# A change to a kernel

A Trainium2 kernel in Tile. Each change is traced through the code before it is run; then its result is given, and at the end why.

## The inputs

From the reference program:

~~~python
D_MODEL = 1024
BATCH = 1
SEQ = 512
DEPTH = 2
N_A = DEPTH // 2
N_B = DEPTH - N_A
MEM_LEN = 256
MEM_HEADS = 4
MEM_DH = D_MODEL // (2 * MEM_HEADS)
MEM_WIDTH = MEM_HEADS * MEM_DH
GLA_HEADS = 4
GLA_DV = D_MODEL // (2 * GLA_HEADS)
GLA_DK = GLA_DV // 2
GLA_QK = GLA_HEADS * GLA_DK
GLA_V = GLA_HEADS * GLA_DV
GLA_RANK = 16
GLA_TAU = 16.0
GLA_CHUNK = 64
NSA_HEADS = 8
NSA_GROUPS = 2
NSA_HPG = NSA_HEADS // NSA_GROUPS
NSA_DH = D_MODEL // (2 * NSA_HEADS)
NSA_WIDTH = NSA_HEADS * NSA_DH
KV_WIDTH = NSA_GROUPS * NSA_DH
CMP_BLOCK = 32
CMP_STRIDE = 16
CMP_HIDDEN = 256
SEL_BLOCK = 64
SEL_TOPN = 16
WINDOW = 512
Q_BLOCK = 128
FFN_DIM = ((8 * D_MODEL // 3 + 127) // 128) * 128
CONV_WIDTH = 3
EPS = 1e-6
A_PROJ = 2 * GLA_QK + 2 * GLA_V + GLA_RANK + MEM_WIDTH
B_PROJ = NSA_WIDTH + 3 * NSA_HEADS + MEM_WIDTH
SHARED_KV_PROJ = 6 * KV_WIDTH
F32 = jnp.float32
DEPTH_2 = 1
D_MIX = D_MODEL
SC_WIDTH = D_MIX // 4
SC_GROUPS = 4
SC_KERNEL = 3
GDN_WIDTH = D_MIX // 2
def setup_inputs(seed=0):
    out = dict(first_inputs(seed))
    for name, value in second_inputs(seed + 1).items():
        if name != "x":
            out[name + "_2"] = value
    return out
def setup_inputs(seed=0):
    import zlib
    import numpy as np
    out = dict(_drawn_inputs(seed))
    spreads = {}
    factors = {'g_mem': 8.0,
     'conv_b': 6.011,
     'a_b_alpha': 8.0,
     'a_g_head': 4.194,
     'g_kv': 8.0,
     'pe_k': 8.0,
     'w_norm_mix_2': 2.681,
     'w_gdn_norm_2': 28.567,
     'w_norm_ffn_2': 12.223,
     'w_norm_final_2': 7.743,
     'g_ffn': 3.217,
     'pe_v': 8.0}
    for name, (base, spread) in spreads.items():
        noise = np.random.default_rng([zlib.crc32(name.encode()), seed]).standard_normal(out[name].shape)
        drawn = base * np.exp(spread * noise) if base else spread * noise
        out[name] = __import__('jax').numpy.asarray(drawn.astype(out[name].dtype))
    for name, factor in factors.items():
        out[name] = (out[name] * factor).astype(out[name].dtype)
    return out
~~~

## The kernel

This version passes the check below. Parts that the changes do not touch are left out, as marked.

~~~python
import math
from contextlib import contextmanager
import numpy as np
import concourse.bacc as bacc
import concourse.bass as bass
import concourse.tile as tile
from concourse import mybir
from concourse.bass_utils import run_bass_kernel_spmd
F32 = mybir.dt.float32
F32R = mybir.dt.float32r
AF = mybir.ActivationFunctionType
ALU = mybir.AluOpType
AX = mybir.AxisListType
PSUM = bass.MemoryType.PSUM
P = 128
T = 512
D = 1024
KC = 8
FF = 2816
NJ = FF // P
EPS = 1e-6
CHUNKS = ((0, 6), (6, 12), (12, 17), (17, 22))
NEG = -1.0e30
def unit_list():
    u = []
    full = tuple(range(KC))
    def f(key, src, l, cols):
        u.append((key, src, l, full, cols, P))
    def t(key, src, l, cols):
        u.append((key + (0,), src, l, (0, 1, 2, 3), cols, len(cols)))
        u.append((key + (1,), src, l, (4, 5, 6, 7), cols, len(cols)))
# ... lines 32 to 83 left out
def unit_map():
    m, off = {}, 0
    for key, src, l, kcs, cols, width in unit_list():
        m[key] = (off, len(kcs), width)
        off += P * len(kcs) * width
    return m, off
VEC = (("gmix", 16), ("gffn", 16), ("gmem", 16), ("gkv", 8), ("gfin", 8), ("wn2", 8), ("wf2", 8),
       ("wfin2", 8), ("cw", 132), ("cb", 44), ("fc2", 132), ("sconv", 6), ("gconv", 48),
       ("ghead", 1), ("gdnn", 1), ("pek", 16), ("pev", 16), ("alog", 16), ("dtb", 16))
CST = (("ident", 128), ("masks", 1024), ("tri", 128), ("strict", 128), ("nlow", 128),
       ("nones", 128), ("negm", 128))
CPH = (("mlev", 1152), ("alibi", 512), ("cdist", 128), ("qsc", 4))
SMALL = (("walpha", 256), ("wck2", 128), ("wcv2", 128))
def offsets(spec):
    m, o = {}, 0
    for n, w in spec:
        m[n] = (o, w)
        o += w
    return m, o
def constants():
# ... lines 104 to 106 left out
    masks = np.zeros((P, 8, P))
    mlev = np.zeros((P, 9, P))
    for l in range(7):
        h = 64 >> l
        blk, up = i // (2 * h), (i // h) % 2
        masks[:, l] = (blk[:, None] == blk[None, :]) & (up[:, None] == 0) & (up[None, :] == 1)
        mid = blk * 2 * h + h
        a = i[:, None]
        hi = (a >= mid[None, :]) & (a <= i[None, :]) & (up[None, :] == 1)
        lo = (a > i[None, :]) & (a < mid[None, :]) & (up[None, :] == 0)
        mlev[:, l] = (hi | lo) / 16.0
    masks[:, 7] = np.eye(P)
    mlev[:, 7] = (i[:, None] <= i[None, :]) / 16.0
    mlev[:, 8] = (i[:, None] > i[None, :]) / 16.0
    c["masks"], c["mlev"] = masks.reshape(P, -1), mlev.reshape(P, -1)
    c["tri"] = i[:, None] <= i[None, :]
    c["strict"] = i[:, None] < i[None, :]
# ... lines 124 to 134 left out
    c["qsc"] = 0.125 * 2.0 ** (np.arange(4)[None, :] + 4 * (i[:, None] >= 64) + 1.0)
    cat = lambda spec: np.concatenate([np.asarray(c[n], np.float32).reshape(P, w) for n, w in spec], axis=1)
    return cat(CST), cat(CPH)
def layout(inp):
# ... lines 139 to 142 left out
    wp = np.zeros(total, np.float32)
    for key, src, l, kcs, cols, width in unit_list():
        w = x[src] if l is None else x[src][l]
        off = m[key][0]
        v = wp[off:off + P * len(kcs) * width].reshape(P, len(kcs), width)
        v[:, :, :len(cols)] = w.reshape(-1, P, w.shape[-1])[list(kcs)][:, :, cols].transpose(1, 0, 2)
    col = lambda a: np.asarray(a, np.float32).reshape(-1, P).T
    rep = lambda a: np.broadcast_to(np.tile(np.asarray(a, np.float32).reshape(-1), 4)[None, :], (P, 16))
    pe = lambda a: a.reshape(16, P).T
    vec = {"gmix": col(x["g_mix"]), "gffn": col(x["g_ffn"]), "gmem": col(x["g_mem"]), "gkv": col(x["g_kv"]),
# ... lines 153 to 156 left out
           "pev": pe(x["pe_v"]), "alog": rep(x["gdn_a_log_2"]), "dtb": rep(x["gdn_dt_bias_2"])}
    vec = np.concatenate([vec[n].reshape(P, w) for n, w in VEC], axis=1)
    wal = np.zeros((P, 256), np.float32)
    wal[:16] = x["a_w_alpha"][0]
    wal[16] = x["a_b_alpha"][0]
    w2 = lambda a: a.reshape(2, P, 64).transpose(1, 0, 2).reshape(P, P)
    small = np.concatenate([wal, w2(x["w_ck2"]), w2(x["w_cv2"])], axis=1)
    ck = lambda a: a.reshape(4, 4, P, 256).transpose(0, 2, 1, 3).reshape(4, P, 1024)
    wc1 = np.stack([ck(x["w_ck1"]), ck(x["w_cv1"])])
# ... lines 166 to 169 left out
    return {k: np.ascontiguousarray(v, dtype=np.float32) for k, v in out.items()}
class Net:
    def __init__(self, tc, ins, out):
        self.tc, self.nc, self.ins, self.out = tc, tc.nc, ins, out
        nc = self.nc
        self.V, self.A, self.G, self.PE = nc.vector, nc.scalar, nc.gpsimd, nc.tensor
        self.umap = unit_map()[0]
        self.voff, self.nv = offsets(VEC)
        self.coff, self.ncst = offsets(CST)
        self.n = 0
        self.flip = 0
        pool = lambda name, bufs, **k: tc.tile_pool(name=name, bufs=bufs, **k)
        self.pools = (pool("keep", 1), pool("wpool", 3), pool("xr", 16), pool("tiny", 6))
        self.stag, self.ptag = "s", "aux"
    def __enter__(self):
        self.keep, self.wpool, self.xr, self.tiny = [p.__enter__() for p in self.pools]
        return self
    def __exit__(self, *a):
        for p in reversed(self.pools):
            p.__exit__(*a)
    @contextmanager
    def phase(self, name, sbuf, psum):
        self.sbufs, self.pbufs = sbuf, psum
        with self.tc.tile_pool(name=name + "_s", bufs=1, reuse_waits="tile") as self.scr, \
                self.tc.tile_pool(name=name + "_p", bufs=1, space=PSUM, reuse_waits="tile") as self.ps:
            yield
    @contextmanager
    def stream(self, stag, ptag):
        old = self.stag, self.ptag
        self.stag, self.ptag = stag, ptag
        yield
        self.stag, self.ptag = old
    def on(self, stag, ptag, gen):
        it = iter(gen)
        while True:
            with self.stream(stag, ptag):
                try:
                    next(it)
                except StopIteration as e:
                    return e.value
            yield
    def name(self, s):
        self.n += 1
        return f"{s}{self.n}"
    def s(self, shape=(P, T), tag=None, bufs=None):
        tag = tag or self.stag
        return self.scr.tile(list(shape), F32, tag=tag, name=self.name(tag), bufs=bufs or self.sbufs[tag])
    def r(self, shape=(P, T), tag=None, bufs=None):
        return self.s(shape, tag, bufs).bitcast(F32R)
    def xsplit(self, src, gain):
        h = self.xr.tile([P, T], F32R, tag="xr", name=self.name("xh"))
        l = self.xr.tile([P, T], F32R, tag="xr", name=self.name("xl"))
        return self.split(src, gain, pair=(h, l))
    def t(self, shape, tag="t", bufs=None):
        tag = self.stag + tag
        return self.tiny.tile(list(shape), F32, tag=tag, name=self.name(tag), bufs=bufs)
    def p(self, shape=(P, T), tag=None):
        tag = tag or self.ptag
        return self.ps.tile(list(shape), F32, tag=tag, name=self.name(tag), bufs=self.pbufs[tag])
    def mm(self):
        return self.p(tag="mm")
    def v(self, name, i=0, n=1):
        o = self.voff[name][0] + i
        return self.vec[:, o:o + n]
    def c(self, name):
        o, w = self.coff[name]
        return self.cst[:, o:o + w]
    def phase_const(self, name):
        o, w = offsets(CPH)[0][name]
        t = self.s((P, w), "c_" + name, 1)
        self.nc.sync.dma_start(out=t, in_=self.ins["cph"][:, o:o + w])
        return t
    def setup(self):
        nc, sync = self.nc, self.nc.sync
        self.x = [self.keep.tile([P, T], F32, name=f"x{k}") for k in range(KC)]
        self.vec = self.keep.tile([P, self.nv], F32, name="vec")
        self.small = self.keep.tile([P, 512], F32, name="small")
        self.cst = self.keep.tile([P, self.ncst], F32, name="cst")
        sync.dma_start(out=self.vec, in_=self.ins["vec"])
        for k in range(KC):
            (sync if k % 2 else nc.scalar).dma_start(out=self.x[k], in_=self.ins["xT"][k])
        self.A.dma_start(out=self.cst, in_=self.ins["cst"])
        self.A.dma_start(out=self.small, in_=self.ins["small"])
        self.ident = self.c("ident")
        self.masks = self.c("masks").rearrange("p (l t) -> p l t", l=8)
        self.ones = self.keep.tile([P, 1], F32, name="ones")
        self.G.memset(self.ones, 1.0)
    def weights(self, *key):
        off, nk, width = self.umap[key]
        n = nk * width
        raw = self.wpool.tile([P, 1024], F32, tag="raw", name=self.name("raw"), bufs=4)
        hi = self.wpool.tile([P, 1024], F32R, tag="whi", name=self.name("whi"), bufs=3)
        lo = self.wpool.tile([P, 1024], F32R, tag="wlo", name=self.name("wlo"), bufs=3)
        self.nc.sync.dma_start(out=raw[:, :n], in_=self.ins["wp"][off:off + P * n].rearrange("(p n) -> p n", p=P))
        self.A.activation(out=hi[:, :n], in_=raw[:, :n], func=AF.Copy)
        self.V.tensor_tensor(out=lo[:, :n], in0=raw[:, :n], in1=hi[:, :n].bitcast(F32), op=ALU.subtract)
        view = lambda t: t[:, :n].rearrange("p (k w) -> p k w", k=nk)
        return view(hi), view(lo)
    def acc3(self, out, wh, wl, xh, xl, first, last):
        mm = self.PE.matmul
        mm(out=out, lhsT=wh, rhs=xh, start=first, stop=False)
        mm(out=out, lhsT=wh, rhs=xl, start=False, stop=False)
        mm(out=out, lhsT=wl, rhs=xh, start=False, stop=last)
    def proj(self, key, xs, n=T):
        wh, wl = self.weights(*key)
        ps = self.mm()
        nk = wh.shape[1]
        for k in range(nk):
            self.acc3(ps[:, :n], wh[:, k], wl[:, k], xs[k][0], xs[k][1], k == 0, k == nk - 1)
        return ps
    def proj_tok(self, key, xs, nt):
        ps = [self.p((P, 2, 256), tag="mm") for _ in range(nt // 2)]
# ... lines 282 to 295 left out
    def split(self, src, gain=None, n=T, lo_eng=None, pair=None):
        h, l = pair or (self.r()[:, :n], self.r()[:, :n])
        if gain is None:
            self.A.activation(out=h, in_=src, func=AF.Copy)
            (lo_eng or self.V).tensor_tensor(out=l, in0=src, in1=h.bitcast(F32), op=ALU.subtract)
        else:
            self.A.activation(out=h, in_=src, func=AF.Copy, scale=gain)
            self.V.scalar_tensor_tensor(out=l, in0=src, scalar=gain, in1=h.bitcast(F32), op0=ALU.mult,
                                        op1=ALU.subtract)
        return h, l
    def table(self):
        self.tc.keep_in_program_order(self.nc.scalar.preload_act_table_set("natural_log_exp_and_others"))
    def sigmoid(self, out, src):
        self.A.activation(out=out, in_=src, func=AF.Abs)
        self.A.activation(out=out, in_=out, func=AF.Exp, scale=-1.0)
        self.A.activation(out=out, in_=out, func=AF.Ln, bias=1.0)
        self.V.scalar_tensor_tensor(out=out, in0=src, scalar=0.0, in1=out, op0=ALU.min, op1=ALU.subtract)
        self.A.activation(out=out, in_=out, func=AF.Exp)
    def silu(self, x, eng=None):
        g = self.s(x.shape)
        self.sigmoid(g, x)
        (eng or self.V).tensor_tensor(out=x, in0=x, in1=g, op=ALU.mult)
    def rsqrt(self, src, shape, scale, eps):
        v, y, w = self.t(shape, "rs_v"), self.t(shape, "rs_y"), self.t(shape, "rs_w")
        self.V.tensor_scalar(out=v, in0=src, scalar1=scale, scalar2=eps, op0=ALU.mult, op1=ALU.add)
        self.A.activation(out=w, in_=v, func=AF.Ln)
        self.A.activation(out=y, in_=w, func=AF.Exp, scale=-0.5)
        self.V.tensor_tensor(out=w, in0=y, in1=y, op=ALU.mult)
        self.V.tensor_tensor(out=w, in0=w, in1=v, op=ALU.mult)
        self.V.tensor_scalar(out=w, in0=w, scalar1=-0.5, scalar2=1.5, op0=ALU.mult, op1=ALU.add)
        o = self.t(shape, "rs_o", bufs=8)
        self.V.tensor_tensor(out=o, in0=y, in1=w, op=ALU.mult)
        return o
    def bcast(self, cols, ps=None):
        ps = self.p() if ps is None else ps
        for t, c in enumerate(cols):
            self.PE.transpose(ps[:, t * P:(t + 1) * P], c.to_broadcast([P, P]), self.ident)
        return ps
    def square_sum(self, tiles, scales=None, n=T, adds=None):
        acc = None
# ... lines 336 to 347 left out
    def col_sum(self, acc, n=T):
        ps = self.p()
        for t in range(n // P):
            self.PE.matmul(out=ps[:, t:t + 1], lhsT=acc[:, t * P:(t + 1) * P], rhs=self.ones, start=True, stop=True)
        return ps[:, :n // P]
    def rstd(self, acc, n=T):
        return self.rsqrt(self.col_sum(acc, n), [P, n // P], 1.0 / D, EPS)
    def spread(self, rs, n=T):
        ps = self.bcast([rs[:, t:t + 1] for t in range(n // P)])
        R = self.s()[:, :n]
        self.V.tensor_copy(R, ps[:, :n])
        return R
    def row_rstd(self, sqs, scale, eps):
        n = len(sqs)
        ps = self.p()
        for i, q in enumerate(sqs):
            for t in range(4):
                self.PE.matmul(out=ps[:, t * n + i:t * n + i + 1], lhsT=q[:, t * P:(t + 1) * P], rhs=self.ones,
                               start=True, stop=True)
        return self.rsqrt(ps[:, :4 * n], [P, 4 * n], scale, eps)
    def stack(self, src, g, n=T):
        a, b = slice(64 * g, 64 * g + 64), slice(64 - 64 * g, 128 - 64 * g)
        o = self.r()[:, :n]
        self.A.activation(out=o[a], in_=src[a], func=AF.Copy)
        self.V.tensor_tensor(out=o[b], in0=src[a], in1=o[a].bitcast(F32), op=ALU.subtract)
        return o
    def twice(self, src, g, h, l):
        a, b = slice(64 * g, 64 * g + 64), slice(64 - 64 * g, 128 - 64 * g)
        self.A.activation(out=h[a], in_=src[a], func=AF.Copy)
        self.V.tensor_tensor(out=l[a], in0=src[a], in1=h[a].bitcast(F32), op=ALU.subtract)
        self.A.activation(out=h[b], in_=src[a], func=AF.Copy)
        self.V.tensor_copy(l[b], l[a].bitcast(F32))
    def mem_kv(self, l):
        M = 256
        xs = []
        acc = None
# ... lines 384 to 402 left out
        if l == 0:
            self.G.tensor_tensor(out=acc[:, :M], in0=acc[:, :M], in1=acc[:, M:], op=ALU.add)
            self.mem_rs = self.keep.tile([P, 2], F32, name="mem_rs")
            self.V.tensor_copy(self.mem_rs, self.rstd(acc, M))
            self.mem_R = self.keep.tile([P, M], F32, name="mem_R")
# ... lines 408 to 423 left out
    def mem_head(self, h, q, mk, mv):
        M = 256
        kT = mk[h // 2][:, h % 2]
        pt = [self.s(), self.s()]
        for half in range(2):
            ps = self.p((P, 2, M))
            mx, sm = self.t([P, 2], "mx"), self.t([P, 2], "sm")
            for i in range(2):
                t = 2 * half + i
                self.PE.matmul(out=ps[:, i], lhsT=q[:, t * P:(t + 1) * P], rhs=kT, start=True, stop=True)
            self.V.tensor_reduce(out=mx, in_=ps, axis=AX.X, op=ALU.max, negate=True)
            e = self.s((P, 2, M))
            for i in range(2):
# ... lines 437 to 446 left out
            for m in range(2):
                self.V.tensor_copy(pt[m][:, half * M:(half + 1) * M], pp[:, m])
        po = self.p()
        for m in range(2):
            self.PE.matmul(out=po, lhsT=mv[m][:, h * P:(h + 1) * P], rhs=pt[m], start=m == 0, stop=m == 1)
        return self.split(po)
    def mem_attend(self, l, name, xs, R):
        mk, mv = yield from self.mem_kv(l)
        out = []
        for h in range(4):
            ps = self.proj((name, h), xs)
            q = self.s()
            self.V.scalar_tensor_tensor(out=q, in0=ps, scalar=P ** -0.5, in1=R, op0=ALU.mult, op1=ALU.mult)
            yield
            out.append(self.mem_head(h, q, mk, mv))
            yield
        return out
    def gla(self, xs, R, rs):
        V, A, G, PE = self.V, self.A, self.G, self.PE
        ident = self.ident
        ps = self.proj(("galr",), xs)
        alr = self.s()[:32]
        G.memset(alr, 1.0)
        V.tensor_tensor(out=alr[:16], in0=ps[:16], in1=R[:16], op=ALU.mult)
        q, k = [], []
        for i in range(2):
            ps = self.proj(("gq", i), xs)
            q.append(self.s())
            V.scalar_tensor_tensor(out=q[i], in0=ps, scalar=0.125, in1=R, op0=ALU.mult, op1=ALU.mult)
            ps = self.proj(("gk", i), xs)
            k.append(self.s())
            V.tensor_tensor(out=k[i], in0=ps, in1=R, op=ALU.mult)
        la = []
        wal = self.small[:17, 0:256]
        for half in range(2):
# ... lines 482 to 490 left out
            h, lo = self.r((P, 2, 256)), self.r((P, 2, 256))
            A.activation(out=h, in_=e, func=AF.Copy)
            V.tensor_tensor(out=lo, in0=e, in1=h.bitcast(F32), op=ALU.subtract)
            la += [(h[:, i], lo[:, i]) for i in range(2)]
        ml = self.s((P, 9, P), "E").rearrange("p l t -> p (l t)")
        o, w = offsets(CPH)[0]["mlev"]
        self.nc.sync.dma_start(out=ml, in_=self.ins["cph"][:, o:o + w])
        mlev = self.scr.tile([P, 1152], F32R, tag="mlev", name="mlev", bufs=1)
        V.tensor_copy(mlev, ml)
        v = [self.s() for _ in range(4)]
        for i in range(2):
            pss = self.proj_tok(("gv", i), xs, 4)
            for t in range(4):
                A.activation(out=v[t][:, i * 256:(i + 1) * 256], in_=pss[t // 2][:, t % 2], func=AF.Copy,
                             scale=rs[:, t:t + 1])
        yield
        outs, rss = [], []
        for p in range(2):
            S = None
            po = [self.p(tag="acc") for _ in range(2)]
            for t in range(4):
                tok = slice(t * P, (t + 1) * P)
                E = self.s((P, 9, P), "E")
                el = self.t([P, 1], "el")
                for g in range(3):
                    ps = self.p((P, 3, P))
                    rhs = mlev[:, g * 384:(g + 1) * 384]
                    sl = slice(p * P, (p + 1) * P)
                    PE.matmul(out=ps, lhsT=la[t][0][:, sl], rhs=rhs, start=True, stop=False)
                    PE.matmul(out=ps, lhsT=la[t][1][:, sl], rhs=rhs, start=False, stop=True)
                    A.activation(out=E[:, 3 * g:3 * g + 3], in_=ps, func=AF.Exp)
                V.tensor_copy(el, E[:, 7, P - 1:])
                for l in range(7):
                    h = 64 >> l
                    f = lambda ap: ap.rearrange("p (b u h) -> p b u h", u=2, h=h)
                    e = f(E[:, l])
                    V.tensor_tensor(out=e[:, :, 1], in0=e[:, :, 1], in1=f(q[p][:, tok])[:, :, 1], op=ALU.mult)
                    G.tensor_tensor(out=e[:, :, 0], in0=e[:, :, 0], in1=f(k[p][:, tok])[:, :, 0], op=ALU.mult)
                V.tensor_tensor(out=E[:, 7], in0=E[:, 7], in1=q[p][:, tok], op=ALU.mult)
                V.tensor_tensor(out=E[:, 8], in0=E[:, 8], in1=k[p][:, tok], op=ALU.mult)
                for hh in range(2):
                    rows = slice(64 * hh, 64 * hh + 64)
                    hd = 2 * p + hh
                    am = self.s((P, 8, P), "am")
                    for g in range(2):
                        ps = self.p((P, 4, P))
                        for l in range(4):
                            lv = 4 * g + l
                            a, b = (E[rows, lv],) * 2 if lv < 7 else (k[p][rows, tok], q[p][rows, tok])
                            PE.matmul(out=ps[:, l], lhsT=a, rhs=b, start=True, stop=True)
                        V.tensor_tensor(out=am[:, 4 * g:4 * g + 4], in0=ps, in1=self.masks[:, 4 * g:4 * g + 4],
                                        op=ALU.mult)
                    G.tensor_tensor(out=am[:, 0:4], in0=am[:, 0:4], in1=am[:, 4:8], op=ALU.add)
                    G.tensor_tensor(out=am[:, 0:2], in0=am[:, 0:2], in1=am[:, 2:4], op=ALU.add)
                    G.tensor_tensor(out=am[:, 0], in0=am[:, 0], in1=am[:, 1], op=ALU.add)
                    o = po[hh][:, tok]
                    PE.matmul(out=o, lhsT=v[t][:, hd * P:(hd + 1) * P], rhs=am[:, 0], start=True, stop=S is None)
                    if S is not None:
                        PE.matmul(out=o, lhsT=S[rows], rhs=E[rows, 7], start=False, stop=True)
                if t == 3:
                    break
                pk = self.p((P, P))
                PE.transpose(pk, E[:, 8], ident)
                kt = self.s((P, P), "kt", 2)
                A.activation(out=kt, in_=pk, func=AF.Copy)
                pS = self.p((P, P))
                for hh in range(2):
                    rows = slice(64 * hh, 64 * hh + 64)
                    hd = 2 * p + hh
                    PE.matmul(out=pS[rows], lhsT=kt[:, rows], rhs=v[t][:, hd * P:(hd + 1) * P], start=True, stop=True)
                Sn = self.s((P, P), "S", 3)
                if S is None:
                    V.tensor_copy(Sn, pS)
                else:
                    V.scalar_tensor_tensor(out=Sn, in0=S, scalar=el, in1=pS, op0=ALU.mult, op1=ALU.add)
                S = Sn
                yield
            sqs = []
            for hh in range(2):
                o, sq = self.s(), self.s()
                A.activation(out=sq, in_=po[hh], func=AF.Square)
                V.tensor_copy(o, po[hh])
                outs.append(o)
                sqs.append(sq)
            rss.append(self.row_rstd(sqs, 1.0 / P, EPS))
            yield
        return outs, rss
    def gated_norm(self, outs, cols, gain, gates):
        cat = []
        for h in range(4):
            pb = self.bcast(cols[h])
            o = outs[h]
            self.V.scalar_tensor_tensor(out=o, in0=o, scalar=gain, in1=pb, op0=ALU.mult, op1=ALU.mult)
            self.V.tensor_tensor(out=o, in0=o, in1=gates[h], op=ALU.mult)
            cat.append(self.split(o, lo_eng=self.G))
        return cat
    def silu_gates(self, name, xs, R):
        out = []
        for i in range(4):
            ps = self.proj((name, i), xs)
            z = self.s()
            self.V.tensor_tensor(out=z, in0=ps, in1=R, op=ALU.mult)
            self.silu(z, self.G)
            out.append(z)
            yield
        return out
    def fill_a(self, xs, R):
        m = yield from self.mem_attend(0, "amq", xs, R)
        yield from self.add_proj("ao", 0, m)
        return (yield from self.silu_gates("gr", xs, R))
    def fill_b(self, xs, R):
        m = yield from self.mem_attend(1, "bmq", xs, R)
        yield from self.add_proj("bo", 0, m)
    def merge(self, *gens, rates=None):
        out, live = [None] * len(gens), list(range(len(gens)))
        while live:
            for i in list(live):
                for _ in range(rates[i] if rates else 1):
                    try:
                        next(gens[i])
                    except StopIteration as e:
                        out[i] = e.value
                        live.remove(i)
                        break
        return out
    def add_proj(self, name, part, cat, done=None):
        for u in range(4):
            wh, wl = self.weights(name, part, u)
            for i in range(2):
                o = 2 * u + i
                ps = self.mm()
                c = slice(i * P, (i + 1) * P)
                for k in range(4):
                    self.acc3(ps, wh[:, k, c], wl[:, k, c], cat[k][0], cat[k][1], k == 0, k == 3)
                self.V.tensor_tensor(out=self.x[o], in0=self.x[o], in1=ps, op=ALU.add)
                if done is not None:
                    done(o)
            yield
    def conv(self, src, taps, width, bias=None, out=None):
        V = self.V
        o = self.s() if out is None else out
        if bias is None:
            V.tensor_scalar(out=o, in0=src[:, 0:T], scalar1=taps(0), scalar2=None, op0=ALU.mult)
        else:
            V.tensor_scalar(out=o, in0=src[:, 0:T], scalar1=taps(0), scalar2=bias, op0=ALU.mult, op1=ALU.add)
        for j in range(1, width):
            V.scalar_tensor_tensor(out=o, in0=src[:, j:j + T], scalar=taps(j), in1=o, op0=ALU.mult, op1=ALU.add)
        return o
    def padded(self, ps, R, width):
        w = width - 1
        t = self.s((P, 520), "pad")
        self.G.memset(t[:, 0:w], 0.0)
        self.V.tensor_tensor(out=t[:, w:w + T], in0=ps, in1=R, op=ALU.mult)
        return t[:, :w + T]
    def ffn(self, b, xs, R, done):
        V, A, G = self.V, self.A, self.G
        def pair(j):
            pa = self.proj(("up", b, j, 0), xs)
            pad = self.padded(pa, R, 3)
            if b < 2:
                c = self.conv(pad, lambda i: self.v("cw", (3 * b + i) * NJ + j), 3, self.v("cb", b * NJ + j))
            else:
                c = self.conv(pad, lambda i: self.v("fc2", 2 * NJ * i + j), 3)
            A.activation(out=c, in_=c, func=AF.Silu)
            pb = self.proj(("up", b, j, 1), xs)
            if b < 2:
                G.tensor_tensor(out=c, in0=c, in1=R, op=ALU.mult)
                V.tensor_tensor(out=c, in0=pb, in1=c, op=ALU.mult)
            else:
                pad = self.padded(pb, R, 3)
                w = self.conv(pad, lambda i: self.v("fc2", 2 * NJ * i + NJ + j), 3)
                G.tensor_tensor(out=c, in0=c, in1=w, op=ALU.mult)
            return self.split(c, lo_eng=self.G)
        def down(ci, gs):
            for o in range(KC):
                ps = self.proj(("dn", b, ci, o), gs)
                V.tensor_tensor(out=self.x[o], in0=self.x[o], in1=ps, op=ALU.add)
                if ci == len(CHUNKS) - 1:
                    done(o)
        held = None
        for ci, (j0, j1) in enumerate(CHUNKS):
            gs = [pair(j0)]
            if held is not None:
                down(*held)
            gs += [pair(j) for j in range(j0 + 1, j1)]
            held = (ci, gs)
        down(*held)
    def feeder(self, gains, square=True, sq_scale=None):
        st = {"xs": [[] for _ in gains], "acc": None}
        def done(o):
            for i, g in enumerate(gains):
                st["xs"][i].append(self.xsplit(self.x[o], g(o)))
            if not square:
                return
            sq = self.s()
            if sq_scale is None:
                self.A.activation(out=sq, in_=self.x[o], func=AF.Square)
            else:
                self.A.activation(out=sq, in_=self.x[o], func=AF.Square, scale=sq_scale(o))
            if st["acc"] is None:
                st["acc"] = sq
            else:
                self.G.tensor_tensor(out=st["acc"], in0=st["acc"], in1=sq, op=ALU.add)
        return st, done
    def compress(self, kv):
        V, A, PE = self.V, self.A, self.PE
        flat = []
        for src, pe in zip(kv, ("pek", "pev")):
            F = [self.s((P, 8, 64)) for _ in range(2)]
# ... lines 700 to 710 left out
        for u in range(4):
            w = []
            for i in range(2):
                w.append(self.wpool.tile([P, 4, 256], F32, tag="raw", name=self.name("raw"), bufs=4))
# ... lines 715 to 720 left out
        hT = []
# ... lines 722 to 739 left out
    def nsa(self, xs, R, rs):
        V, A, G, PE = self.V, self.A, self.G, self.PE
# ... lines 742 to 762 left out
        VSW = self.s((P, 4, 256), "VSW")
# ... lines 764 to 781 left out
        VC = self.s((64, 64), "VC", 1)
        V.tensor_copy(VC, pv)
        yield
        ps = self.proj(("gl",), xs)
        glr = self.s()
        V.tensor_tensor(out=glr[:24], in0=ps[:24], in1=R[:24], op=ALU.mult)
# ... lines 788 to 790 left out
        gates = self.s((P, 4, 8, 3), "gates", 1)
# ... lines 792 to 794 left out
        def scores(j, Q, qt):
# ... lines 796 to 834 left out
            return ec, es
        def values(qt, ec, es, po):
            tok = slice(qt * P, qt * P + P)
            pt = self.p((64, P), "tp")
# ... lines 839 to 860 left out
        for j in range(4):
# ... lines 862 to 864 left out
            Q = [self.stack(t, hh) for hh in range(2)]
# ... lines 866 to 893 left out
    def stick(self, xs, R, rs):
        V, A, G, PE = self.V, self.A, self.G, self.PE
        low = self.keep.tile([P, 2, P], F32R, name="low")
# ... lines 897 to 955 left out
    def gdn_gates(self, xs, R):
        V, A, PE = self.V, self.A, self.PE
        ps = self.proj(("gab",), xs)
        row = self.s()
        V.tensor_tensor(out=row[:8], in0=ps[:8], in1=R[:8], op=ALU.mult)
# ... lines 961 to 963 left out
        k = lambda n: self.keep.tile([P, 16], F32, name=n)
        f = lambda ap: ap.rearrange("p (c h) -> p c h", c=4)
        x, g, e, beta = k("g_x"), k("g_g"), k("g_e"), k("g_beta")
        V.tensor_tensor(out=f(x), in0=pt[:, :, 0:4], in1=f(self.v("dtb", 0, 16)), op=ALU.add)
        A.activation(out=e, in_=x, func=AF.Abs)
        A.activation(out=e, in_=e, func=AF.Exp, scale=-1.0)
        A.activation(out=e, in_=e, func=AF.Ln, bias=1.0)
        V.scalar_tensor_tensor(out=x, in0=x, scalar=0.0, in1=e, op0=ALU.max, op1=ALU.add)
        A.activation(out=g, in_=self.v("alog", 0, 16), func=AF.Exp)
        V.scalar_tensor_tensor(out=g, in0=x, scalar=-1.0, in1=g, op0=ALU.mult, op1=ALU.mult)
# ... lines 974 to 977 left out
        PE.matmul(out=pc[:, 0], lhsT=self.c("tri"), rhs=g, start=True, stop=True)
        PE.matmul(out=pc[:, 1], lhsT=self.c("nones"), rhs=g, start=True, stop=True)
        Gc, nG, eG, tot, tail = k("g_c"), k("g_n"), k("g_eg"), k("g_tot"), k("g_tail")
        V.tensor_copy(Gc, pc[:, 0])
        V.tensor_scalar(out=nG, in0=pc[:, 0], scalar1=-1.0, scalar2=None, op0=ALU.mult)
        V.scalar_tensor_tensor(out=tail, in0=pc[:, 1], scalar=-1.0, in1=nG, op0=ALU.mult, op1=ALU.add)
        A.activation(out=tail, in_=tail, func=AF.Exp)
        A.activation(out=tot, in_=pc[:, 1], func=AF.Exp, scale=-1.0)
        A.activation(out=eG, in_=Gc, func=AF.Exp)
        V.tensor_tensor(out=eG, in0=eG, in1=beta, op=ALU.mult)
        return Gc, nG, eG, tot, tail, beta
    def gdn_head(self, h, xs, R, gt):
        V, A, G, PE = self.V, self.A, self.G, self.PE
# ... lines 991 to 1003 left out
        sq = []
# ... lines 1005 to 1008 left out
        rs = self.row_rstd(sq, 1.0, EPS)
        yield
        pb = self.bcast([rs[:, 2 * t:2 * t + 1] for t in range(4)])
        V.scalar_tensor_tensor(out=q, in0=q, scalar=P ** -0.5, in1=pb, op0=ALU.mult, op1=ALU.mult)
        pb = self.bcast([rs[:, 2 * t + 1:2 * t + 2] for t in range(4)])
        V.tensor_tensor(out=k, in0=k, in1=pb, op=ALU.mult)
        pb = self.bcast([col(beta, c) for c in range(4)])
        kb = self.s()
        V.tensor_tensor(out=kb, in0=k, in1=pb, op=ALU.mult)
        pg = self.bcast([col(Gc, c) for c in range(4)])
        DT, eg = self.s(), self.s()
        A.activation(out=eg, in_=pg, func=AF.Exp)
# ... lines 1021 to 1024 left out
        A.activation(out=DT, in_=DT, func=AF.Exp)
        yield
        hf = lambda: [self.s((P, 256), "h") for _ in range(2)]
        U, AT = hf(), self.s()
        ps = self.p()
# ... lines 1030 to 1036 left out
        two = lambda f: [f(slice(c * P, c * P + P)) for c in range(2)]
        W = hf()
# ... lines 1039 to 1042 left out
        tok = []
# ... lines 1044 to 1063 left out
        kt, vt = tok
        Wb, wT = hf(), hf()
        row = lambda a, i: a[:, h::4][:, 2 * i:2 * i + 2].unsqueeze(2).to_broadcast([P, 2, P])
        for i in range(2):
            V.tensor_tensor(out=c2(Wb[i]), in0=c2(W[i]), in1=row(beta, i), op=ALU.mult)
            G.tensor_tensor(out=c2(W[i]), in0=c2(W[i]), in1=row(beG, i), op=ALU.mult)
            pw = self.p((P, 256))
            two(lambda s: PE.matmul(out=pw[:, s], lhsT=kt[:, 256 * i + s.start:256 * i + s.stop], rhs=W[i][:, s],
                                    start=True, stop=True))
            A.activation(out=wT[i], in_=pw, func=AF.Copy, scale=-1.0)
        yield
        S = None
        po = self.p(tag="acc")
        for c in range(4):
            s = slice(c * P, c * P + P)
            s2 = slice(c % 2 * P, c % 2 * P + P)
            pn = self.p((P, P))
            PE.matmul(out=pn, lhsT=Wb[c // 2][:, s2], rhs=vt[:, s], start=True, stop=S is None)
            if S is not None:
                PE.matmul(out=pn, lhsT=wT[c // 2][:, s2], rhs=S, start=False, stop=True)
            vn = self.s((P, P), "vn")
            V.tensor_copy(vn, pn)
            if c < 3:
                vs = self.s((P, P), "vn")
                A.activation(out=vs, in_=pn, func=AF.Copy, scale=col(tail, c))
            yield
            if c < 3:
                pS = self.p((P, P))
                PE.matmul(out=pS, lhsT=kt[:, s], rhs=vs, start=True, stop=True)
                Sn = self.s((P, P), "S")
                if S is None:
                    V.tensor_copy(Sn, pS)
                else:
                    V.scalar_tensor_tensor(out=Sn, in0=S, scalar=col(tot, c), in1=pS, op0=ALU.mult, op1=ALU.add)
            PE.matmul(out=po[:, s], lhsT=vn, rhs=AT[:, s], start=True, stop=S is None)
            if S is not None:
                PE.matmul(out=po[:, s], lhsT=S, rhs=eg[:, s], start=False, stop=True)
            S = Sn
            yield
        o, sq = self.s(), self.s()
        A.activation(out=sq, in_=po, func=AF.Square)
        V.tensor_copy(o, po)
        rs = self.row_rstd([sq], 1.0 / P, EPS)
        return o, [rs[:, t:t + 1] for t in range(4)]
    def gdn_rest(self, k, v, q, eg, DT, AT, out):
        four = lambda f: [f(slice(c * P, c * P + P)) for c in range(4)]
        ps = self.p()
        four(lambda sl: self.PE.matmul(out=ps[:, sl], lhsT=k[:, sl], rhs=q[:, sl], start=True, stop=True))
        self.V.tensor_tensor(out=AT, in0=ps, in1=DT, op=ALU.mult)
        self.G.tensor_tensor(out=eg, in0=eg, in1=q, op=ALU.mult)
        yield
        for a in (k, v):
            ps = self.p()
            four(lambda sl: self.PE.transpose(ps[:, sl], a[:, sl], self.ident))
            out.append(self.s())
            self.A.activation(out=out[-1], in_=ps, func=AF.Copy)
            yield
    def heads(self, xs, R, gt, lag):
# ... lines 1122 to 1130 left out
                        live.discard(h)
            tick += 1
            yield
        return out
    def fill_c(self, xs, R, rs):
        a = yield from self.stick(xs, R, rs)
        b = yield from self.short_conv(xs, R)
        yield from self.add_proj("mo", 0, b + a)
        return (yield from self.silu_gates("dz", xs, R))
    def run(self):
        V = self.V
        seq = lambda g: self.merge(g)[0]
        with self.phase("a", {"s": 22, "f": 15, "E": 3, "am": 2}, {"mm": 3, "aux": 3, "acc": 2}):
            self.setup()
            self.table()
            st, done = self.feeder([lambda o: self.v("gmix", o)])
            for o in range(KC):
                done(o)
            xs = st["xs"][0]
            rs = self.rstd(st["acc"])
            R = self.spread(rs)
            (outs, rss), gates = self.merge(self.gla(xs, R, rs), self.on("f", "mm", self.fill_a(xs, R)), rates=(1, 3))
            cols = [[rss[h // 2][:, 2 * t + h % 2:2 * t + h % 2 + 1] for t in range(4)] for h in range(4)]
            cat = self.gated_norm(outs, cols, self.v("ghead"), gates)
            st, done = self.feeder([lambda o: self.v("gffn", o)])
            seq(self.add_proj("ao", 1, cat, done))
            rs = self.rstd(st["acc"])
        ffn = {"s": 44, "pad": 4}, {"mm": 6, "aux": 2}
        with self.phase("af", *ffn):
            R = self.spread(rs)
            xs = st["xs"][0]
            st, done = self.feeder([lambda o: self.v("gmix", 8 + o)])
            self.ffn(0, xs, R, done)
            self.table()
            rs = self.rstd(st["acc"])
        with self.phase("b", {"s": 29, "f": 13, "KS": 4, "VSW": 1, "hT": 3},
                        {"mm": 2, "S": 2, "tp": 2, "acc": 1, "aux": 1}):
            R = self.spread(rs)
            xs = st["xs"][0]
            ocat, _ = self.merge(self.nsa(xs, R, rs), self.on("f", "mm", self.fill_b(xs, R)), rates=(1, 1))
            st, done = self.feeder([lambda o: self.v("gffn", 8 + o)])
            seq(self.add_proj("bo", 1, ocat, done))
            rs = self.rstd(st["acc"])
        with self.phase("bf", *ffn):
            R = self.spread(rs)
            gw = self.t([P, 8], "gw", 1)
            V.tensor_tensor(out=gw, in0=self.v("gfin", 0, 8), in1=self.v("wn2", 0, 8), op=ALU.mult)
            xs = st["xs"][0]
            st, done0 = self.feeder([lambda o: gw[:, o:o + 1]])
            st2, done1 = self.feeder([], sq_scale=lambda o: self.v("gfin", o))
            def both(o):
                done0(o)
                done1(o)
# ... lines 1184 to 1189 left out
            V.tensor_tensor(out=t1, in0=t1, in1=ss, op=ALU.mult)
            r2 = self.rsqrt(t1, [P, 4], 1.0 / D, EPS)
            V.tensor_tensor(out=t2, in0=r1, in1=r2, op=ALU.mult)
        sb = {"s": 16, "f": 11, "pad": 3, "sv": 4, "vn": 4, "S": 2, "h": 16}
        for j in range(4):
            sb.update({f"e{j}": 1, f"z{j}": 1, f"m{j}": 2})
        with self.phase("c", sb, {"mm": 3, "aux": 3, "acc": 1, "sacc": 1}):
            R1 = self.spread(r1)
            R = self.spread(t2)
# ... lines 1199 to 1202 left out
            gt = self.gdn_gates(xs, R)
            heads, gates = self.merge(self.heads(xs, R, gt, (0, 10, 20, 30)),
                                      self.on("f", "mm", self.fill_c(xs, R, t2)), rates=(1, 1))
            gcat = self.gated_norm([a[0] for a in heads], [a[1] for a in heads], self.v("gdnn"), gates)
            st, done = self.feeder([lambda o: self.v("wf2", o)])
            seq(self.add_proj("mo", 1, gcat, done))
            rs = self.rstd(st["acc"])
        with self.phase("cf", *ffn):
            R = self.spread(rs)
# ... lines 1212 to 1215 left out
            R = self.spread(self.rstd(st["acc"]))
# ... lines 1217 to 1221 left out
def body(tc, ins, out):
    with Net(tc, ins, out) as net:
        net.run()
def kernel(**inputs):
    arrays = layout(inputs)
    nc = bacc.Bacc("TRN2", target_bir_lowering=False, num_devices=1)
    ins = {n: nc.dram_tensor(n, a.shape, mybir.dt.from_np(a.dtype), kind="ExternalInput").ap()
           for n, a in arrays.items()}
    out = nc.dram_tensor("yT", (KC, P, T), F32, kind="ExternalOutput").ap()
    with tile.TileContext(nc) as tc:
        body(tc, ins, out)
    r = run_bass_kernel_spmd(nc, [arrays], core_ids=[0])
    return np.ascontiguousarray(np.asarray(r.results[0]["yT"]).reshape(D, T).T)[None]
~~~

## The check

Each version is built for the chip and then run in the instruction-level simulator with its race detector on. The run must end, and the outputs must be finite and agree with the reference within bounds. A version can fail by a data race, a semaphore race, a deadlock, NaN or inf, wrong values, a read of memory that it has not written, or a refusal by the build. The simulator fills memory that was never written with NaN and refuses most reads of bytes that still belong to an earlier tile. Tile gives a tile its slot at its first write; tiles of one tag take their slots in the order in which the code first writes them, while other ready work may be reordered; a deadlock over slots is found when the kernel is built. The race detector takes semaphore waits and drains, with what follows from them, as order. Queue order serves between TensorE's matmuls and transposes, except in the row-tile case below; on another engine it does not order a compute instruction's write after an earlier compute instruction's read, whatever the distance. It also counts as data races, when nothing orders them, two engines on one PSUM bank and 32-partition quadrant, reads included; two matmuls from different row tiles of one tiling mode into one bank and quadrant; and two Pool instructions in which different Q7 cores both read or both write the same 16 partitions, the cores being counted from each operand's start partition. A wait on an engine's compute instruction covers its earlier compute instructions. Most reads of SBUF or PSUM bytes last written under another tensor's name are refused, padding included.

## Change 1, to the kernel above

~~~diff
--- before.py
+++ after.py
@@ -179,7 +179,7 @@
         self.n = 0
         self.flip = 0
         pool = lambda name, bufs, **k: tc.tile_pool(name=name, bufs=bufs, **k)
-        self.pools = (pool("keep", 1), pool("wpool", 3), pool("xr", 16), pool("tiny", 6))
+        self.pools = (pool("keep", 1), pool("wpool", 3), pool("xr", 16), pool("tiny", 4))
         self.stag, self.ptag = "s", "aux"
     def __enter__(self):
         self.keep, self.wpool, self.xr, self.tiny = [p.__enter__() for p in self.pools]
@@ -504,12 +504,13 @@
                 A.activation(out=v[t][:, i * 256:(i + 1) * 256], in_=pss[t // 2][:, t % 2], func=AF.Copy,
                              scale=rs[:, t:t + 1])
         yield
-        outs, rss = [], []
-        for p in range(2):
-            S = None
-            po = [self.p(tag="acc") for _ in range(2)]
-            for t in range(4):
-                tok = slice(t * P, (t + 1) * P)
+        S = [None, None]
+        out = self.s((P, 4, T), "go")
+        for t in range(4):
+            tok = slice(t * P, (t + 1) * P)
+            po = [self.p((P, 2, P), "acc") for _ in range(2)]
+            Es, els = [], []
+            for p in range(2):
                 E = self.s((P, 9, P), "E")
                 el = self.t([P, 1], "el")
                 for g in range(3):
@@ -528,53 +529,53 @@
                     G.tensor_tensor(out=e[:, :, 0], in0=e[:, :, 0], in1=f(k[p][:, tok])[:, :, 0], op=ALU.mult)
                 V.tensor_tensor(out=E[:, 7], in0=E[:, 7], in1=q[p][:, tok], op=ALU.mult)
                 V.tensor_tensor(out=E[:, 8], in0=E[:, 8], in1=k[p][:, tok], op=ALU.mult)
-                for hh in range(2):
-                    rows = slice(64 * hh, 64 * hh + 64)
-                    hd = 2 * p + hh
-                    am = self.s((P, 8, P), "am")
-                    for g in range(2):
-                        ps = self.p((P, 4, P))
-                        for l in range(4):
-                            lv = 4 * g + l
-                            a, b = (E[rows, lv],) * 2 if lv < 7 else (k[p][rows, tok], q[p][rows, tok])
-                            PE.matmul(out=ps[:, l], lhsT=a, rhs=b, start=True, stop=True)
-                        V.tensor_tensor(out=am[:, 4 * g:4 * g + 4], in0=ps, in1=self.masks[:, 4 * g:4 * g + 4],
-                                        op=ALU.mult)
-                    G.tensor_tensor(out=am[:, 0:4], in0=am[:, 0:4], in1=am[:, 4:8], op=ALU.add)
-                    G.tensor_tensor(out=am[:, 0:2], in0=am[:, 0:2], in1=am[:, 2:4], op=ALU.add)
-                    G.tensor_tensor(out=am[:, 0], in0=am[:, 0], in1=am[:, 1], op=ALU.add)
-                    o = po[hh][:, tok]
-                    PE.matmul(out=o, lhsT=v[t][:, hd * P:(hd + 1) * P], rhs=am[:, 0], start=True, stop=S is None)
-                    if S is not None:
-                        PE.matmul(out=o, lhsT=S[rows], rhs=E[rows, 7], start=False, stop=True)
-                if t == 3:
-                    break
+                Es.append(E)
+                els.append(el)
+                yield
+            for hd in range(4):
+                p, hh = divmod(hd, 2)
+                E = Es[p]
+                rows = slice(64 * hh, 64 * hh + 64)
+                am = self.s((P, 8, P), "am")
+                for g in range(2):
+                    ps = self.p((P, 4, P))
+                    for l in range(4):
+                        lv = 4 * g + l
+                        a, b = (E[rows, lv],) * 2 if lv < 7 else (k[p][rows, tok], q[p][rows, tok])
+                        PE.matmul(out=ps[:, l], lhsT=a, rhs=b, start=True, stop=True)
+                    V.tensor_tensor(out=am[:, 4 * g:4 * g + 4], in0=ps, in1=self.masks[:, 4 * g:4 * g + 4], op=ALU.mult)
+                at = self.s((P, P), "at")
+                V.tensor_reduce(out=at, in_=am.rearrange("p l t -> p t l"), axis=AX.X, op=ALU.add)
+                o = po[hh][:, p]
+                PE.matmul(out=o, lhsT=v[t][:, hd * P:(hd + 1) * P], rhs=at, start=True, stop=t == 0)
+                if t:
+                    PE.matmul(out=o, lhsT=S[p][rows], rhs=E[rows, 7], start=False, stop=True)
+                if hh == 0 or t == 3:
+                    continue
                 pk = self.p((P, P))
                 PE.transpose(pk, E[:, 8], ident)
-                kt = self.s((P, P), "kt", 2)
+                kt = self.s((P, P), "kt")
                 A.activation(out=kt, in_=pk, func=AF.Copy)
                 pS = self.p((P, P))
-                for hh in range(2):
-                    rows = slice(64 * hh, 64 * hh + 64)
-                    hd = 2 * p + hh
-                    PE.matmul(out=pS[rows], lhsT=kt[:, rows], rhs=v[t][:, hd * P:(hd + 1) * P], start=True, stop=True)
-                Sn = self.s((P, P), "S", 3)
-                if S is None:
+                for i in range(2):
+                    PE.matmul(out=pS[64 * i:64 * i + 64], lhsT=kt[:, 64 * i:64 * i + 64],
+                              rhs=v[t][:, (2 * p + i) * P:(2 * p + i + 1) * P], start=True, stop=True)
+                Sn = self.s((P, P), "S")
+                if t == 0:
                     V.tensor_copy(Sn, pS)
                 else:
-                    V.scalar_tensor_tensor(out=Sn, in0=S, scalar=el, in1=pS, op0=ALU.mult, op1=ALU.add)
-                S = Sn
+                    V.scalar_tensor_tensor(out=Sn, in0=S[p], scalar=els[p], in1=pS, op0=ALU.mult, op1=ALU.add)
+                S[p] = Sn
                 yield
-            sqs = []
             for hh in range(2):
-                o, sq = self.s(), self.s()
-                A.activation(out=sq, in_=po[hh], func=AF.Square)
-                V.tensor_copy(o, po[hh])
-                outs.append(o)
-                sqs.append(sq)
-            rss.append(self.row_rstd(sqs, 1.0 / P, EPS))
-            yield
-        return outs, rss
+                A.activation(out=out[:, hh::2, tok], in_=po[hh], func=AF.Copy)
+        sqs = []
+        for h in range(4):
+            sq = self.s()
+            A.activation(out=sq, in_=out[:, h], func=AF.Square)
+            sqs.append(sq)
+        rs = self.row_rstd(sqs, 1.0 / P, EPS)
+        return [out[:, h] for h in range(4)], [[rs[:, 4 * t + h:4 * t + h + 1] for t in range(4)] for h in range(4)]
     def gated_norm(self, outs, cols, gain, gates):
         cat = []
         for h in range(4):
@@ -1140,7 +1141,7 @@
     def run(self):
         V = self.V
         seq = lambda g: self.merge(g)[0]
-        with self.phase("a", {"s": 22, "f": 15, "E": 3, "am": 2}, {"mm": 3, "aux": 3, "acc": 2}):
+        with self.phase("a", {"s": 18, "f": 14, "E": 3, "am": 2, "go": 1, "at": 2, "kt": 2, "S": 4}, {"mm": 3, "aux": 3, "acc": 2}):
             self.setup()
             self.table()
             st, done = self.feeder([lambda o: self.v("gmix", o)])
@@ -1149,8 +1150,7 @@
             xs = st["xs"][0]
             rs = self.rstd(st["acc"])
             R = self.spread(rs)
-            (outs, rss), gates = self.merge(self.gla(xs, R, rs), self.on("f", "mm", self.fill_a(xs, R)), rates=(1, 3))
-            cols = [[rss[h // 2][:, 2 * t + h % 2:2 * t + h % 2 + 1] for t in range(4)] for h in range(4)]
+            (outs, cols), gates = self.merge(self.gla(xs, R, rs), self.on("f", "mm", self.fill_a(xs, R)), rates=(2, 3))
             cat = self.gated_norm(outs, cols, self.v("ghead"), gates)
             st, done = self.feeder([lambda o: self.v("gffn", o)])
             seq(self.add_proj("ao", 1, cat, done))
@@ -1163,11 +1163,11 @@
             self.ffn(0, xs, R, done)
             self.table()
             rs = self.rstd(st["acc"])
-        with self.phase("b", {"s": 29, "f": 13, "KS": 4, "VSW": 1, "hT": 3},
+        with self.phase("b", {"s": 28, "f": 13, "KS": 4, "VSW": 1, "hT": 3},
                         {"mm": 2, "S": 2, "tp": 2, "acc": 1, "aux": 1}):
             R = self.spread(rs)
             xs = st["xs"][0]
-            ocat, _ = self.merge(self.nsa(xs, R, rs), self.on("f", "mm", self.fill_b(xs, R)), rates=(1, 1))
+            ocat, _ = self.merge(self.nsa(xs, R, rs), self.on("f", "mm", self.fill_b(xs, R)), rates=(2, 3))
             st, done = self.feeder([lambda o: self.v("gffn", 8 + o)])
             seq(self.add_proj("bo", 1, ocat, done))
             rs = self.rstd(st["acc"])
~~~

### Trace

1. The diff, hunk by hunk.
- `tiny` pool default bufs go from 6 to 4. Tags touched in the printed lines: rs_v, rs_y, rs_w, el, mx, sm. `rs_o` keeps bufs=8.
- The `gla` loop is swapped, t outer and p inner. New tile `out` (tag go, [P,4,512]). `po` becomes two [P,2,128] "acc" PSUM tiles per t. `Es` and `els` hold both p.
- Head loop: a VectorE `tensor_reduce` into `at` replaces three Pool adds. Output goes to `po[hh][:, p]`. The state update comes after hh=1. `kt` and `S` take bufs from the phase dict.
- Tail: `po` is copied into `out[:, hh::2, tok]`, four `sq` tiles are made, one `row_rstd` runs with n=4.
- Phase a: s 22→18, f 15→14, go 1, at 2, kt 2, S 4, rates (2,3).
- Phase b: s 29→28, rates (2,3).

2. Values in the head loop. hd=0..3 gives (p,hh) = (0,0), (0,1), (1,0), (1,1).
- `am.rearrange("p l t -> p t l")` with AX.X sums the 8 levels, the same sum as the removed adds. The operands are fp32 SBUF on VectorE, and the reordered dims are element steps inside a partition. The reduce reads all of `am`, written by g=0,1.
- At t=1, hd=0 and hd=1 read `S[0][rows]`. `S[p] = Sn` comes after hd=1's matmul, so both heads see the old state.
- At t=0 `S` is never read (`if t:`). At t=3 `continue` skips the update.
- `els[p]` is copied before `E[:, 7]` is multiplied by q, so it holds the decay.

3. Two groups share the bank `po[0]`: hd=0 in columns 0..127 and hd=2 in columns 128..255. Does hd=2's `start=True` spoil hd=0? The Trainium skill (PSUM — Partial Sum Buffer) states that a first matmul clears bits, not data, and that matmuls complete in program order. The two matmuls of hd=0 are written before hd=2's pair, and the second accumulates onto the first, so the data stay intact.

4. Row tiles. `po[0]` receives the K=64 state matmul only with rows 0..63 (hd=0,2). `po[1]` receives it only with rows 64..127 (hd=1,3). The K=128 matmuls are another tiling mode. The `pS` halves are column tiles in different quadrants. Neither `po` tile takes writes from two row tiles of one mode.

5. Indices of the tail. `out[:, 0::2, tok]` is heads 0,2 = `po[0][:, p]` for p=0,1. `1::2` is heads 1,3. All 4×512 columns are written by t=3. `row_rstd` puts token tile t, head i at column `t*n+i` = 4t+h, which is what the return reads. Only ScalarE reads `po` now.

6. Small tags.
- E has 3 slots, with 2 live per t. `ml` is freed after its copy.
- S has 4 slots: old and new for two p gives 4 at most.
- `el` has 2 live per t. With 4 slots, t=2 reuses the t=0 slots, whose tiles are read by nothing after the write.
- at, kt, am and acc each free within their head or t.
- `rsqrt` uses one tile per tag per call.
- `mx` and `sm` take two per `mem_head` in the printed lines, under 4.

7. Tag s in phase a, 18 slots of 2 KiB. Long-lived during `gla`: R 1, q and k 4, `la` h/lo for two halves 4, v 4, total 13. `acc`, `sq`, `alr` and `e` are brief and fit in the remaining 5. After t=3, q, k, la and v die. Four `sq` come next, then `gated_norm` holds 8 split tiles, then the feeder adds `acc` and `sq`: about 11 with R. Since `outs` moved to go, 18 suffices.

8. Tag f, 14 slots. `mem_attend` keeps 8 split tiles until `add_proj("ao", 0)`. In the last head the printed lines hold: 6 earlier splits, `q`, 2 `pt`, `e`, plus `mk` (2) and `mv` (2) if they carry tag f, total 14. By the time `split(po)` needs 2, `q`, `e`, `mk` and `pt` have no later readers, since the `po` matmuls precede the split. The peak sits on the limit. The deciding allocations in `mem_kv` are left out.

9. PSUM across streams. `gla` uses "mm" only before its first yield. The fill stream uses "mm" alone, and `gla` uses aux and acc afterwards. Banks stay 3+3+2 = 8. In phase b the counts are 2+2+2+1+1, unchanged. The new rates move where `nsa` and `fill_b` interleave on "mm" (2 slots) and on whi/wlo (3 slots). Interleaving happens only at yields. Whether an "mm" tile stays open across a yield in `nsa` is left out, as is the s peak against 28.

10. SBUF in phase a, bytes per partition.
- Scratch before: s 45056, f 30720, E 3×4608 = 13824, am 8192, mlev 4608, kt 1024, S 1536; total 104960.
- Scratch after: s 36864, f 28672, E 13824, am 8192, mlev 4608, go 8192, at 1024, kt 1024, S 2048; total 104448.
- The printed tags shrink by 512.
- Tiny: shapes now reach [P,16] fp32 = 64 bytes, a size `rs_*` had not reached in phase a. Default slots fall from 6 to 4. Growth is at most a few hundred bytes. Phase b shrinks by 2048.
- Space does not grow on the printed lines.

11. Removed waits. The Pool adds on `am` go, and with them only edges that Tile derives per tile. The new reduce follows VectorE writes of `am` on the same tile, a read after write that Tile tracks. The next `am` write into that slot waits for the tile's release. `gated_norm` writes `out[:, h]` in place after ScalarE's Square read. It depends on that read through `rs`, which is computed from `sq`.

12. Weighing. No fault is shown by printed lines. The riskiest new access is hd=2's `start=True` matmul into the bank holding hd=0's result. It is closed by `o = po[hh][:, p]`, which gives disjoint columns with the earlier group already written. The open risk is a slot deadlock from f=14, phase b s=28 or tiny=4, decided in lines left out. The forecast is a pass.

Verdict before the run: it passes the check (chance of passing: 60 in 100).

### Result

The version passed the check.

## Why change 1 passed

A near version failed with a data race:

~~~text
PsumBankConflict: PSUM bank conflict (core 0): PE WRITE(acc258_1419) and the earlier PE WRITE(acc258_1419) both use PSUM bank 6, partitions 0-31, and nothing orders them: the earlier instruction is PE instruction #774 and engine PE is only synchronized with PE instructions through #772. PSUM collision: two Tensor Engine matmuls from different row tiles (stationary operands at SBUF partitions 0 and 64, tiling mode 64x128) write the same PSUM bank quadrant (partitions 0-127 and 0-127) without ordering. The PE array runs different row tiles of one tiling mode concurrently; on trn2 this is NRT error 1004 (PSUM_COLLISION) at 4 or more fp32 columns per matmul and silently wrong sums at 1-2 columns [cut]
~~~

From that version to this one:

~~~diff
--- before.py
+++ after.py
@@ -509,5 +509,5 @@
         for t in range(4):
             tok = slice(t * P, (t + 1) * P)
-            po = self.p((P, 4, P), "acc")
+            po = [self.p((P, 2, P), "acc") for _ in range(2)]
             Es, els = [], []
             for p in range(2):
@@ -547,5 +547,5 @@
                 at = self.s((P, P), "at")
                 V.tensor_reduce(out=at, in_=am.rearrange("p l t -> p t l"), axis=AX.X, op=ALU.add)
-                o = po[:, hd]
+                o = po[hh][:, p]
                 PE.matmul(out=o, lhsT=v[t][:, hd * P:(hd + 1) * P], rhs=at, start=True, stop=t == 0)
                 if t:
@@ -568,5 +568,6 @@
                 S[p] = Sn
                 yield
-            A.activation(out=out[:, :, tok], in_=po, func=AF.Copy)
+            for hh in range(2):
+                A.activation(out=out[:, hh::2, tok], in_=po[hh], func=AF.Copy)
         sqs = []
         for h in range(4):
~~~

The weak place is the state matmul `PE.matmul(out=o, lhsT=S[p][rows], rhs=E[rows, 7], start=False, stop=True)`. Its stationary operand has 64 partitions and starts at 0 for hh=0 and at 64 for hh=1, so the two are different row tiles.

The Trainium skill (PSUM — Partial Sum Buffer) states that different row tiles must not write one bank at the same time, and that software has to order them. The message states the same rule.

In the near version, `po = self.p((P, 4, P), "acc")` is 4×128×4 = 2048 bytes per partition, one bank. There `o = po[:, hd]` sent both row tiles into that bank. The message names bank 6, stationary partitions 0 and 64, and mode 64x128. Of the writes to `po`, only the state matmuls have a 64-partition stationary operand, so the pair is the state matmuls of an even and an odd head at some t ≥ 1. Disjoint columns did not help.

This version allocates two "acc" tiles, each in its own bank, and writes `o = po[hh][:, p]`. `po[0]` takes state matmuls only from rows 0..63 (hd=0,2), and `po[1]` only from rows 64..127 (hd=1,3). The original kernel had the same protection through `po[hh][:, tok]`.

For 128 columns the skill and the message both give error 1004 on trn2. Neither version was run on a chip.

The trace in hindsight. Step 4 decided the case: it split the K=64 state matmuls by hh across the two `po` banks. Step 12 ranked the wrong risk first, hd=2's `start=True`. The near version also had disjoint columns in one bank, and it failed on row tiles. The totals of step 10 recount to 104960 and 104448, and the 13 tiles of step 7 recount as well. Step 8 guessed the tags of `mk` and `mv`. Steps 8 and 9 left the slot peaks to left-out lines in `mem_kv` and `nsa`. The run settles those doubts: f=14, phase b s=28, tiny=4 and the new rates build without deadlock.

To carry over. When several heads' outputs are packed into one PSUM tile, list the start partition of every stationary operand with fewer than 128 partitions that writes it. Matmuls from different row tiles of one tiling mode that write the same partition quadrant need separate banks or an ordering between them, even when their columns are disjoint.
